# A change to a kernel

A Trainium2 kernel in Tile. Each change is traced through the code before it is run; then its result is given, and at the end why.

## The inputs

From the reference program:

~~~python
D_MODEL = 1024
BATCH = 1
SEQ = 256
DEPTH = 2
HEAD_DIM = 64
N_HEADS = D_MODEL // HEAD_DIM
MIX_WIDTH = N_HEADS * HEAD_DIM
N_MIXERS = 3
Q_BLOCK = 128
ROPE_THETA = 10000.0
EPS = 1e-6
NEG_INF = -1e30
BIG = 1e30
SCALE = HEAD_DIM ** -0.5
NSA_KV_HEADS = 4
NSA_CMP_LEN = 32
NSA_CMP_STRIDE = 16
NSA_SLC_LEN = 64
NSA_TOPK = 16
NSA_WINDOW = 512
NSA_Q_BLOCK = 64
A_IN = MIX_WIDTH + 6 * NSA_KV_HEADS * HEAD_DIM + 3 * N_HEADS + MIX_WIDTH
SWA_KV_HEADS = 2
SWA_WINDOW = 128
B_IN = MIX_WIDTH + 2 * SWA_KV_HEADS * HEAD_DIM + MIX_WIDTH
C_IN = 3 * MIX_WIDTH + N_HEADS + MIX_WIDTH
kernel_name = 'hybrid_nsa_swasink_fox_trunk'
_drawn_inputs = setup_inputs
def setup_inputs(seed: int = 0) -> dict:
    key = jax.random.key(seed)
    keys = iter(jax.random.split(key, 32))
    n_a, n_b, n_c = layer_counts()
    def nrm(shape, scale):
        return scale * jax.random.normal(next(keys), shape, jnp.float32)
    def gain(shape):
        return 1.0 + nrm(shape, 0.02)
    cmp_flat = NSA_CMP_LEN * HEAD_DIM
    return {
        'x': nrm((BATCH, SEQ, D_MODEL), 1.0),
        'positions': jnp.broadcast_to(jnp.arange(SEQ, dtype=jnp.int32), (BATCH, SEQ)),
        'norm_gains': gain((DEPTH, D_MODEL)),
        'a_w_in': nrm((n_a, D_MODEL, A_IN), D_MODEL ** -0.5),
        'a_q_gain': gain((n_a, HEAD_DIM)),
        'a_k_gain': gain((n_a, 3, HEAD_DIM)),
        'a_cmp_pos': nrm((n_a, 2, NSA_CMP_LEN, HEAD_DIM), 0.1),
        'a_cmp_w1': nrm((n_a, 2, cmp_flat, HEAD_DIM), cmp_flat ** -0.5),
        'a_cmp_w2': nrm((n_a, 2, HEAD_DIM, HEAD_DIM), HEAD_DIM ** -0.5),
        'a_w_out': nrm((n_a, MIX_WIDTH, D_MODEL), MIX_WIDTH ** -0.5),
        'b_w_in': nrm((n_b, D_MODEL, B_IN), D_MODEL ** -0.5),
        'b_q_gain': gain((n_b, HEAD_DIM)),
        'b_k_gain': gain((n_b, HEAD_DIM)),
        'b_sinks': nrm((n_b, N_HEADS), 0.5),
        'b_w_out': nrm((n_b, MIX_WIDTH, D_MODEL), MIX_WIDTH ** -0.5),
        'c_w_in': nrm((n_c, D_MODEL, C_IN), D_MODEL ** -0.5),
        'c_forget_bias': 4.0 + nrm((n_c, N_HEADS), 0.5),
        'c_q_gain': gain((n_c, HEAD_DIM)),
        'c_k_gain': gain((n_c, HEAD_DIM)),
        'c_w_out': nrm((n_c, MIX_WIDTH, D_MODEL), MIX_WIDTH ** -0.5),
    }
def setup_inputs(seed=0):
    import zlib
    import numpy as np
    out = dict(_drawn_inputs(seed))
    spreads = {}
    factors = {'norm_gains': 7.527,
     'a_q_gain': 8.0,
     'a_k_gain': 8.0,
     'a_cmp_pos': 4.287,
     'b_q_gain': 8.0,
     'b_k_gain': 8.0,
     'b_sinks': 62.347}
    for name, (base, spread) in spreads.items():
        noise = np.random.default_rng([zlib.crc32(name.encode()), seed]).standard_normal(out[name].shape)
        drawn = base * np.exp(spread * noise) if base else spread * noise
        out[name] = jnp.asarray(drawn.astype(out[name].dtype))
    for name, factor in factors.items():
        out[name] = (out[name] * factor).astype(out[name].dtype)
    return out
~~~

## The kernel

This version passes the check below.

~~~python
from contextlib import ExitStack
import numpy as np
import concourse.bass as bass
import concourse.tile as tile
from concourse import mybir
from concourse.masks import make_identity
from concourse._compat import with_exitstack
F32 = mybir.dt.float32
F32R = mybir.dt.float32r
BF = mybir.dt.bfloat16
I32 = mybir.dt.int32
AF = mybir.ActivationFunctionType
ALU = mybir.AluOpType
AX = mybir.AxisListType
PSUM = bass.MemoryType.PSUM
T = 256
D = 1024
HD = 64
NH = 16
EPS = 1e-6
NEG = -1e30
HP, HPZ, HPS, HPT, HPQ, HPF = 200, 200, 0, 100, 0, 0
RSC, QLO = 'p', 'd'
WPS = ('d', 'd', 'd', 'd', 'd', 'd', 'd', 'd', 'd')
PHASES = (4, 13, 23, 29, 37, 43, 49, 55)
PSC0 = 'dp'
PSC1 = 'pp'
PSL = 'pppd'
SQE = 'aaaa'
RSK, KLO = 'p', 'dp'
OZH, QHI, KHI = 'a', 'a', 'a'
KTM = 'pd'
ZE = 'dp'
OZL, RTE, SSE = 'd', 'p', 'd'
NQS, NW1, NWARM, NRAW, NWHL, NP, NPT = 2, 4, 13, 5, 5, 11, 3
TWO_PI_1 = 6.28125
TWO_PI_2 = float((np.float32(2 * np.pi - 6.28125).view(np.int32) & np.int32(-4096)).view(np.float32))
TWO_PI_3 = float(np.float32(2 * np.pi - 6.28125 - TWO_PI_2))
INV_2PI = float(np.float32(1.0 / (2 * np.pi)))
MAGIC = 12582912.0
PI_LOW = 3.1415925
class Pool:
    def __init__(self, eng):
        self.eng = eng
    def tensor_tensor(self, out, a, b, op):
        self.eng.tensor_tensor(out, a, b, op=op)
    def tensor_scalar(self, out, a, s0, s1, op0, op1=None):
        if op1 is None:
            s1, op1 = 1.0, ALU.mult
        self.eng.tensor_scalar(out, a, s0, s1, op0=op0, op1=op1)
    def memset(self, out, value):
        self.eng.memset(out, value)
    def tensor_copy(self, out, a):
        self.eng.tensor_scalar(out, a, 1.0, 1.0, op0=ALU.mult, op1=ALU.mult)
def swap_halves(ap, n):
    p, h, d = ap.ap
    return bass.AP(tensor=ap.tensor, offset=ap.offset + 32, ap=[list(p), list(h), [-32, 2], [1, 32]])
def halves(ap):
    return ap.rearrange("p n (a b) -> p n a b", a=2)
@with_exitstack
def tile_hybrid_trunk(ctx: ExitStack, tc: tile.TileContext, x, positions, norm_gains, a_w_in, a_cmp_pos,
                      a_cmp_w2, a_w_out, b_w_in, b_w_out, small, cmp_w1, out):
    nc = tc.nc
    pool = Pool(nc.gpsimd)
    ENG = {'d': nc.vector, 'p': pool}
    xd = x[0]
    outd = out[0]
    awi, awo, bwi, bwo = a_w_in[0], a_w_out[0], b_w_in[0], b_w_out[0]
    const = ctx.enter_context(tc.tile_pool(name="const", bufs=1))
    wpool = ctx.enter_context(tc.tile_pool(name="wpool", bufs=NWHL))
    work = ctx.enter_context(tc.tile_pool(name="work", bufs=2))
    ps_s = ctx.enter_context(tc.tile_pool(name="ps_s", bufs=2, space=PSUM))
    ps_t = ctx.enter_context(tc.tile_pool(name="ps_t", bufs=2, space=PSUM))
    ps_a = ctx.enter_context(tc.tile_pool(name="ps_a", bufs=1, space=PSUM))
    def bank(name, tag="s"):
        return ps_s.tile([128, 512], F32, name=name, tag=tag)
    def banks(name, tag="acc"):
        return [bank(f"{name}{h}", tag) for h in range(2)]
    def mm(o, l, r, start, stop):
        nc.tensor.matmul(o, lhsT=l, rhs=r, start=start, stop=stop)
    warm = work.tile([128, 256], BF, name="warm", tag="sq", bufs=1)
    nc.gpsimd.memset(warm, 0.0)
    def warm_up(n):
        pw = bank("pw", "acc")
        for i in range(n):
            mm(pw[:, 0:256], warm[:, 0:128], warm, True, True)
    def load_x(name):
        xt = work.tile([128, 2, D], F32, name=name, tag="big", bufs=1)
        for h in range(2):
            nc.sync.dma_start(xt[:, h], xd[h * 128:(h + 1) * 128, :])
        return [xt[:, h] for h in range(2)]
    nload, NLOW = [0], 4
    npt = [0]
    WHS = ('aap', 'a', 'aad', 'aad', 'a', 'a', 'a', 'a', 'a')
    PTE = 'a'
    def copy_to(eng, dst, src):
        if eng == 'a':
            nc.scalar.activation(dst, src, AF.Copy)
        else:
            ENG[eng].tensor_copy(dst, src)
    def load_raw(w, k0, nk, c0, n, step=None):
        raw = wpool.tile([128, nk, n], F32, name="wraw", tag="wraw", bufs=NRAW)
        for k in range(0, nk, step or nk):
            ks = slice((k0 + k) * 128, (k0 + k + (step or nk)) * 128)
            nc.sync.dma_start(raw[:, k:k + (step or nk)], w[ks, c0:c0 + n].rearrange("(k p) n -> p k n", p=128))
        return raw
    def split_w(raw, step=None):
        wh = wpool.tile(list(raw.shape), F32R, name="wh", tag="wh")
        wl = wpool.tile(list(raw.shape), F32R, name="wl", tag="wl")
        with tc.high_priority(offset=HP if nload[0] >= NLOW else 0):
            hp_ = WHS[sum(nload[0] >= n for n in PHASES)]
            for k in range(0, raw.shape[1], step or raw.shape[1]):
                ks = slice(k, k + (step or raw.shape[1]))
                copy_to(hp_[nload[0] % len(hp_)], wh[:, ks], raw[:, ks])
            pat = WPS[sum(nload[0] >= n for n in PHASES)]
            eng = pat[nload[0] % len(pat)]
            nload[0] += 1
            cut = {'d': raw.shape[1], 'p': 0, 'b': raw.shape[1] // 2}[eng]
            cuts = [(nc.vector, slice(0, cut)), (pool, slice(cut, raw.shape[1]))]
            if step:
                cuts = [((nc.vector, pool)[k >= cut], slice(k, k + 1)) for k in range(raw.shape[1])]
            for e_, ks in cuts:
                if ks.stop > ks.start:
                    e_.tensor_tensor(wl[:, ks], raw[:, ks], wh[:, ks].bitcast(F32), op=ALU.subtract)
        return wh, wl
    def load_w(w, k0, nk, c0, n):
        return split_w(load_raw(w, k0, nk, c0, n))
    xt0 = work.tile([128, 2, D], F32, name="x", tag="big", bufs=1)
    xh = [xt0[:, h] for h in range(2)]
    grows = work.tile([16, 128], F32, name="grows", tag="rt2")
    posi = const.tile([128, 2], I32, name="posi")
    sm = work.tile([128, 432], F32, name="sm", tag="zt", bufs=1)
    first_w = []
    FK = 1
    def early(c):
        if c in "abcd":
            h, n = "abcd".index(c) // 2, "abcd".index(c) % 2
            nc.sync.dma_start(xh[h][:, 512 * n:512 * n + 512], xd[128 * h:128 * h + 128, 512 * n:512 * n + 512])
        elif c == "g":
            nc.sync.dma_start(grows, norm_gains.rearrange("l (k p) -> (l k) p", p=128))
        elif c == "p":
            nc.sync.dma_start(posi, positions.rearrange("o (h p) -> p (o h)", p=128))
        elif c == "m":
            nc.sync.dma_start(sm, bass.AP(tensor=small.tensor, offset=small.offset, ap=[[0, 128], [1, 432]]))
        else:
            n = len(first_w)
            first_w.append(load_raw(awi, 2 * n, 2, 1024, 512, 1 if n < FK else None))
    for c in 'acgwbdmpww':
        early(c)
    warm_up(NWARM)
    ident0 = work.tile([128, 128], F32, name="ident0", tag="rt1")
    make_identity(nc, ident0)
    identr = const.tile([128, 128], F32R, name="identr")
    nc.vector.tensor_copy(identr, ident0)
    ident = identr.bitcast(F32)
    gT = const.tile([128, 16], F32, name="gT")
    pg = ps_t.tile([128, 16], F32, name="pg", tag="pt")
    nc.tensor.transpose(pg, grows, ident[0:16, 0:16])
    nc.vector.tensor_copy(gT, pg)
    mask = const.tile([128, 512], F32, name="mask")
    cmask = const.tile([128, 2, 16], F32, name="cmask")
    valid = const.tile([128, 1], F32, name="valid")
    hmask = const.tile([64, 4], F32, name="hmask")
    def make_masks():
        nc.gpsimd.memset(mask, 0.0)
        nc.gpsimd.memset(cmask, 0.0)
        for c in (128, 384):
            nc.gpsimd.affine_select(out=mask[:, c:c + 128], in_=mask[:, c:c + 128], pattern=[[-1, 128]],
                                    compare_op=ALU.is_ge, fill=NEG, base=0, channel_multiplier=1)
        nc.gpsimd.affine_select(out=mask[:, 0:128], in_=mask[:, 0:128], pattern=[[1, 128]], compare_op=ALU.is_gt, fill=NEG,
                                base=0, channel_multiplier=-1)
        nc.gpsimd.affine_select(out=cmask, in_=cmask, pattern=[[128, 2], [-16, 16]], compare_op=ALU.is_ge, fill=NEG,
                                base=-31, channel_multiplier=1)
        nc.gpsimd.memset(valid, 1.0)
        nc.gpsimd.affine_select(out=valid, in_=valid, pattern=[[0, 1]], compare_op=ALU.is_ge, fill=0.0, base=-31,
                                channel_multiplier=1)
        nc.gpsimd.memset(hmask, 0.5)
        nc.gpsimd.affine_select(out=hmask, in_=hmask, pattern=[[-16, 4]], compare_op=ALU.is_ge, fill=0.0, base=0,
                                channel_multiplier=1)
        nc.gpsimd.affine_select(out=hmask, in_=hmask, pattern=[[16, 4]], compare_op=ALU.is_ge, fill=0.0, base=15,
                                channel_multiplier=-1)
    halfpi = const.tile([128, 1], F32, name="halfpi")
    nc.gpsimd.memset(halfpi, float(np.pi / 2))
    mhalf = const.tile([128, 1], F32, name="mhalf")
    nc.gpsimd.memset(mhalf, -0.5)
    def rsqrt(dst, src, a, b):
        shape = list(src.shape)
        m = work.tile(shape, F32, name="rs_m", tag="rs_m")
        y = work.tile(shape, F32, name="rs_y", tag="rs_y")
        t = work.tile(shape, F32, name="rs_t", tag="rs_t")
        nc.vector.tensor_scalar(m, src, a, b, op0=ALU.mult, op1=ALU.add)
        nc.vector.tensor_scalar(t.bitcast(I32), m.bitcast(I32), 1, None, op0=ALU.logical_shift_right)
        nc.vector.tensor_scalar(y.bitcast(I32), t.bitcast(I32), -1.0, 1597463007.0, op0=ALU.mult, op1=ALU.add)
        for i in range(3):
            nc.vector.tensor_tensor(t, y, y, op=ALU.mult)
            nc.vector.scalar_tensor_tensor(t, t, -0.5, m, op0=ALU.mult, op1=ALU.mult)
            nc.vector.scalar_tensor_tensor(dst if i == 2 else y, t, 1.5, y, op0=ALU.add, op1=ALU.mult)
    def row_rsqrt(dst, s0, s1, a):
        ss = work.tile(list(dst.shape), F32, name="rs_h", tag="rs_h")
        nc.vector.tensor_tensor(ss, s0, s1, op=ALU.add)
        rsqrt(dst, ss, a, EPS)
    def split(hi, lo, src, first, second):
        copy_to(first, hi, src)
        ENG[second].tensor_tensor(lo, src, hi.bitcast(F32), op=ALU.subtract)
    GE = 'ad'
    def norm_transpose(xt, layer, hT, h, ns=(0, 1)):
        for n in ns:
            pt = ps_t.tile([128, 4, 128], F32, name="ptn", tag="pt")
            for k in range(4):
                nc.tensor.transpose(pt[:, k], xt[:, (4 * n + k) * 128:(4 * n + k + 1) * 128], ident)
            for k in range(4):
                kk = 4 * n + k
                gk = gT[:, 8 * layer + kk:8 * layer + kk + 1]
                hi = hT[:, 0, kk, h * 128:(h + 1) * 128]
                if GE[kk % len(GE)] == 'a':
                    nc.scalar.activation(hi, pt[:, k], AF.Copy, scale=gk)
                else:
                    nc.vector.tensor_scalar(hi, pt[:, k], gk, None, op0=ALU.mult)
                nc.vector.scalar_tensor_tensor(hT[:, 1, kk, h * 128:(h + 1) * 128], pt[:, k], gk, hi.bitcast(F32),
                                               op0=ALU.mult, op1=ALU.subtract)
    def spread(r):
        rows = work.tile([128, T], F32, name="rrows", tag="rrows", bufs=1)
        ones = work.tile([128, 128], F32, name="ones", tag="rt2")
        nc.vector.memset(ones, 1.0)
        pr = ps_t.tile([128, T], F32, name="pr", tag="pt")
        for h in range(2):
            dg = work.tile([128, 128], F32, name="dg", tag="rt1")
            nc.vector.tensor_scalar(dg, ident, r[:, h:h + 1], None, op0=ALU.mult)
            mm(pr[:, h * 128:(h + 1) * 128], ones, dg, True, True)
        nc.scalar.activation(rows, pr, AF.Copy)
        return rows
    def proj(acc, hT, h, w, nk, k0):
        wh, wl = w
        for k in range(nk):
            hh = hT[:, 0, k0 + k, h * 128:(h + 1) * 128]
            hl = hT[:, 1, k0 + k, h * 128:(h + 1) * 128]
            for i, (s, m) in enumerate(((hh, wh), (hh, wl), (hl, wh))):
                mm(acc, s, m[:, k, :], k0 + k == 0 and i == 0, k0 + k == 7 and i == 2)
    def sumsq(dst, ps, n, r):
        sq = work.tile([128, n, HD], F32, name="sq", tag="sq", bufs=1)
        nc.scalar.activation(sq, ps, AF.Square, scale=r)
        ENG[SSE].tensor_reduce(dst, sq, axis=AX.X, op=ALU.add)
    def rope_terms(ps, n, h, tab, eng='d'):
        t1 = work.tile([128, n, HD], F32, name="rt1", tag="rt1")
        t2 = work.tile([128, n, HD], F32, name="rt2", tag="rt2")
        if tab is None:
            c = trig0[:, h, 2, None, None, :].to_broadcast([128, n, 2, 32])
            s = trig0[:, h, None, 0:2, :].to_broadcast([128, n, 2, 32])
        else:
            c = halves(tabc[:, h, tab:tab + 1]).to_broadcast([128, n, 2, 32])
            s = halves(tabs[:, h, tab:tab + 1]).to_broadcast([128, n, 2, 32])
        nc.vector.tensor_tensor(halves(t1), halves(ps), c, op=ALU.mult)
        ENG[eng].tensor_tensor(halves(t2), swap_halves(ps, n), s, op=ALU.mult)
        return t1, t2
    def dup(ap, n):
        return ap[:, :, None, :].to_broadcast([128, n, 2, HD])
    def heads(ap):
        return ap.rearrange("p (n d) -> p n d", d=HD)
    def q_prep(pss, tab, qTs, h0, rf, nrq):
        ssq = work.tile([128, 2, 8], F32, name="qssq", tag="qssq")
        ts = [rope_terms(pss[h], 8, h, tab, 'd') for h in range(2)]
        for h in range(2):
            sumsq(ssq[:, h], pss[h], 8, rf[:, h:h + 1])
        for h in range(2):
            t1, t2 = ts[h]
            ENG[RTE].tensor_tensor(t1, t1, t2, op=ALU.add)
            qs = work.tile([128, 8, 2, HD], F32R, name="qs", tag="qs", bufs=NQS)
            split(qs[:, :, 0, :], qs[:, :, 1, :], t1, QHI, QLO)
            for b in range(2):
                pt = ps_t.tile([128, 4, 128], F32R, name="ptq", tag="pt")
                for i in range(4):
                    nc.tensor.transpose(pt[:, i], qs[:, 4 * b + i].rearrange("p a d -> p (a d)"), identr)
                nc.scalar.activation(qTs[h][:, h0 + 4 * b:h0 + 4 * b + 4, :], pt, AF.Copy)
        root = work.tile([128, 2, 8], F32, name="qr", tag="qr")
        pool.tensor_scalar(ssq, ssq, 1.0, HD * EPS, op0=ALU.mult, op1=ALU.add)
        pool.tensor_tensor(root, ssq, mhalf[:, :, None].to_broadcast([128, 2, 8]), op=ALU.pow)
        pool.tensor_scalar(nrq[:, :, h0:h0 + 8], root, -1.0, 1.0, op0=ALU.mult, op1=ALU.mult)
    def k_prep(pss, ng, tab, kt, c0, rf):
        ssq = work.tile([128, 2, ng], F32, name="kssq", tag="kssq")
        r = work.tile([128, 2, ng], F32, name="kr", tag="kr")
        for h in range(2):
            sumsq(ssq[:, h], pss[h], ng, rf[:, h:h + 1])
        ts = [rope_terms(pss[h], ng, h, tab, 'd') for h in range(2)]
        rsqrt(r, ssq, 1.0 / HD, EPS)
        for h in range(2):
            t1, t2 = ts[h]
            ENG[RTE].tensor_tensor(t1, t1, t2, op=ALU.add)
            ENG[RSK].tensor_tensor(t1, t1, r[:, h, :, None].to_broadcast([128, ng, HD]), op=ALU.mult)
            kp = work.tile([128, 2, ng, 2, HD], F32R, name="kp", tag="qs", bufs=NQS)
            for part in range(2):
                ks = kp[:, part]
                if part == 0:
                    if KHI == 'a':
                        nc.scalar.activation(ks, dup(t1, ng), AF.Copy)
                    else:
                        for a in range(2):
                            ENG[KHI].tensor_copy(ks[:, :, a], t1)
                else:
                    for a in range(2):
                        ENG[KLO[a]].tensor_tensor(ks[:, :, a], t1, kp[:, 0, :, a].bitcast(F32), op=ALU.subtract)
                pt = ps_t.tile([128, ng, 128], F32R, name="ptk", tag="pt")
                for g in range(ng):
                    nc.tensor.transpose(pt[:, g], ks[:, g].rearrange("p a d -> p (a d)"), identr)
                nc.scalar.activation(kt[:, part, :, c0[h]:c0[h] + 128], pt, AF.Copy)
    def z_gate(hT, wd, c0, zt, g, rows):
        pz = ps_a.tile([128, 2, T], F32, name="pz", tag="pz")
        for c in range(2):
            w = load_w(wd, 0, 8, c0 + 128 * (2 * g + c), 128)
            for k in range(8):
                sh, sl = w[0][:, k, :], w[1][:, k, :]
                for i, (s, m) in enumerate(((sh, hT[:, 0, k]), (sh, hT[:, 1, k]), (sl, hT[:, 0, k]))):
                    mm(pz[:, c], s, m, c == 0 and k == 0 and i == 0, c == 1 and k == 7 and i == 2)
        th = work.tile([128, 2, T], F32, name="zth", tag="zth", bufs=1)
        with tc.high_priority(offset=HPZ):
            zg = zt[:, 2 * g:2 * g + 2, :]
            nc.vector.tensor_tensor(zg, pz, rows[:, None, :].to_broadcast([128, 2, T]), op=ALU.mult)
            nc.scalar.activation(th, zg, AF.Tanh, scale=0.5)
            if ZE[g % len(ZE)] == 'd':
                nc.vector.scalar_tensor_tensor(zg, th, 1.0, zg, op0=ALU.add, op1=ALU.mult)
            else:
                nc.gpsimd.tensor_scalar(th, th, 1.0, 1.0, op0=ALU.add, op1=ALU.mult)
                nc.gpsimd.tensor_tensor(zg, th, zg, op=ALU.mult)
    def blocks2(ap):
        return ap.rearrange("p (b t) -> p b t", b=2)
    def scores(p, s, mk, nr, floor, nm, total):
        nc.vector.tensor_tensor_reduce(out=p, in0=s, in1=mk, scale=nr, scalar=floor, op0=ALU.add, op1=ALU.min,
                                       accum_out=nm)
        nc.scalar.activation(p, p, AF.Exp, scale=-1.0, bias=nm, accum_out=total)
    def finish_unit(po, zt, h, g4, oz):
        if g4 == 3 and h == 1 and 1:
            zs = zt[:, 6:8, 128:256]
            hi, lo = oz[:, 0, 6:8, :], oz[:, 1, 6:8, :]
            of = work.tile([128, 2, 128], F32, name="of", tag="of")
            nc.vector.scalar_tensor_tensor(hi, po, 0.5, zs, op0=ALU.mult, op1=ALU.mult)
            nc.vector.scalar_tensor_tensor(of, po, 0.5, zs, op0=ALU.mult, op1=ALU.mult)
            nc.vector.tensor_tensor(lo, of, hi.bitcast(F32), op=ALU.subtract)
            return
        of = work.tile([128, 2, 128], F32, name="of", tag="of")
        nc.vector.scalar_tensor_tensor(of, po, 0.5, zt[:, 2 * g4:2 * g4 + 2, h * 128:(h + 1) * 128], op0=ALU.mult,
                                       op1=ALU.mult)
        split(oz[:, 0, 2 * g4:2 * g4 + 2, :], oz[:, 1, 2 * g4:2 * g4 + 2, :], of, OZH, OZL)
    def pv(po, blocks, first):
        for i, (v, ptb) in enumerate(blocks):
            pr = ptb.rearrange("p (a b) t -> p a b t", b=2)
            for par in range(2):
                mm(po[64 * par:64 * par + 64], v, pr[:, :, par, :], first and i == 0, i == len(blocks) - 1)
    def transpose_p(srcs):
        pt = ps_t.tile([128, 4, 128], F32, name="ptp", tag="pt")
        for i, s in enumerate(srcs):
            nc.tensor.transpose(pt[:, i], s, ident)
        sb = work.tile([128, 4, 128], F32, name="ptsb", tag="ptsb", bufs=NPT)
        with tc.high_priority(offset=HPT):
            copy_to(PTE[npt[0] % len(PTE)], sb, pt)
            npt[0] += 1
        return sb
    def out_proj(oz, w, xt, sq_out, last):
        ws = {}
        pys = [banks("pya", "acc"), banks("pyb", "s")]
        acc = [[pys[n][h] for n in range(2)] for h in range(2)]
        KM = 3
        if last:
            tail = ps_a.tile([128, 256], F32, name="tail", tag="pz")
        order = [(kk, n, h) for n in range(2) for kk in range(KM) for h in range(2)]
        order += [(kk, n, h) for h in range(2) for n in range(2) for kk in range(KM, 4)]
        for kk, n, h in order:
            if (kk, n) not in ws:
                ws[kk, n] = load_w(w, 2 * kk, 2, 512 * n, 512)
            wh, wl = ws[kk, n]
            for k in range(2):
                sh, sl = oz[h][:, 0, 2 * kk + k, :], oz[h][:, 1, 2 * kk + k, :]
                if last and h == 1 and n == 1:
                    continue
                for i, (s, m) in enumerate(((sh, wh), (sh, wl), (sl, wh))):
                    mm(acc[h][n], s, m[:, k, :], kk == 0 and k == 0 and i == 0, kk == 3 and k == 1 and i == 2)
            if last and h == 1 and n == 1:
                for q in range(2):
                    for k in range(2):
                        sh, sl = oz[h][:, 0, 2 * kk + k, :], oz[h][:, 1, 2 * kk + k, :]
                        for i, (s, m) in enumerate(((sh, wh), (sh, wl), (sl, wh))):
                            mm(tail if q else acc[h][n][:, 0:256], s, m[:, k, 256 * q:256 * q + 256],
                               kk == 0 and k == 0 and i == 0, kk == 3 and k == 1 and i == 2)
            if kk == 3:
                sl_ = slice(512 * n, 512 * (n + 1))
                if last:
                    for c0, c1, src in (((512, 768, acc[h][n][:, 0:256]), (768, 1024, tail)) if h == 1 and n == 1
                                        else ((512 * n, 512 * n + 512, acc[h][n]),)):
                        nc.vector.tensor_tensor(xt[h][:, c0:c1], src, xt[h][:, c0:c1], op=ALU.add)
                        nc.sync.dma_start(outd[h * 128:(h + 1) * 128, c0:c1], xt[h][:, c0:c1])
                else:
                    nc.vector.tensor_tensor(xt[h][:, sl_], acc[h][n], xt[h][:, sl_], op=ALU.add)
                    sq = work.tile([128, 512], F32, name="xsq", tag="sq", bufs=1)
                    nc.scalar.activation(sq, xt[h][:, sl_], AF.Square, accum_out=sq_out[:, n, h:h + 1])
    hT = work.tile([128, 2, 8, T], F32R, name="hT", tag="hT", bufs=1)
    r0 = const.tile([128, 2], F32, name="r0")
    r0h = const.tile([128, 2], F32, name="r0h")
    r1 = const.tile([128, 2], F32, name="r1")
    nrq0 = const.tile([128, 2, NH], F32, name="nrq0")
    nrq1 = const.tile([128, 2, NH], F32, name="nrq1")
    with tc.high_priority(offset=1000):
        for n in range(2):
            for h in range(2):
                norm_transpose(xh[h], 0, hT, h, (n,))
    def row_factors():
        sq = work.tile([128, 2, D], F32, name="x2", tag="oz")
        s2 = work.tile([128, 4], F32, name="ss2", tag="sqs")
        for h in range(2):
            for n in range(2):
                xs, so = xh[h][:, 512 * n:512 * n + 512], s2[:, 2 * h + n:2 * h + n + 1]
                if SQE[2 * h + n] == 'a':
                    nc.scalar.activation(sq[:, h, 512 * n:512 * n + 512], xs, AF.Square, accum_out=so)
                else:
                    nc.vector.tensor_tensor_reduce(out=sq[:, h, 512 * n:512 * n + 512], in0=xs, in1=xs, scale=1.0,
                                                   scalar=0.0, op0=ALU.mult, op1=ALU.add, accum_out=so)
        row_rsqrt(r0, s2[:, 0:4:2], s2[:, 1:4:2], 1.0 / D)
        nc.vector.tensor_scalar(r0h, r0, 0.5, None, op0=ALU.mult)
    rows0 = []
    sinks = const.tile([128, NH], F32, name="sinks")
    kgain0 = const.tile([64, HD], F32, name="kgain0")
    posf = const.tile([128, 2], F32, name="posf")
    trig0 = const.tile([128, 2, 3, 32], F32, name="trig0")
    tabc = const.tile([128, 2, 6, HD], F32, name="tabc")
    tabs = const.tile([128, 2, 6, HD], F32, name="tabs")
    nsink = const.tile([128, NH], F32, name="nsink")
    def rope_tables(cp):
        trig = cp.tile([128, 2, 3, 32], F32, name="trig")
        gains = sm[:, 0:384].rearrange("p (g d) -> p g d", d=HD)
        inv_freq = sm[:, 384:416]
        eng = ENG['p']
        nc.vector.tensor_copy(posf, posi)
        ang = work.tile([128, 2, 32], F32, name="ang", tag="rt1")
        for h in range(2):
            eng.tensor_scalar(ang[:, h], inv_freq, posf[:, h:h + 1], None, op0=ALU.mult)
        kf = work.tile([128, 2, 32], F32, name="kf", tag="rt2")
        tm = work.tile([128, 2, 32], F32, name="tm", tag="rt1")
        eng.tensor_scalar(kf, ang, INV_2PI, MAGIC, op0=ALU.mult, op1=ALU.add)
        eng.tensor_scalar(kf, kf, -MAGIC, None, op0=ALU.add)
        for c in (TWO_PI_1, TWO_PI_2, TWO_PI_3):
            eng.tensor_scalar(tm, kf, -c, None, op0=ALU.mult)
            eng.tensor_tensor(ang, tm, ang, op=ALU.add)
        eng.tensor_scalar(ang, ang, PI_LOW, -PI_LOW, op0=ALU.min, op1=ALU.max)
        aba = work.tile([128, 2, 32], F32, name="aba", tag="rt2")
        nc.scalar.activation(trig[:, :, 1, :], ang, AF.Sin)
        nc.vector.scalar_tensor_tensor(aba, ang, -1.0, ang, op0=ALU.mult, op1=ALU.max)
        nc.scalar.activation(trig[:, :, 2, :], aba, AF.Sin, bias=halfpi, scale=-1.0)
        eng.tensor_scalar(trig[:, :, 0, :], trig[:, :, 1, :], -1.0, None, op0=ALU.mult)
        for h in range(2):
            nc.vector.tensor_scalar(trig0[:, h], trig[:, h], r0[:, h:h + 1], None, op0=ALU.mult)
        for lo, hi, tr in ((0, 4, trig0), (4, 6, trig)):
            for h in range(2):
                nc.gpsimd.tensor_tensor(halves(tabc[:, h, lo:hi]), halves(gains[:, lo:hi]),
                                        tr[:, h, 2, None, None, :].to_broadcast([128, hi - lo, 2, 32]), op=ALU.mult)
                nc.gpsimd.tensor_tensor(halves(tabs[:, h, lo:hi]), swap_halves(gains[:, lo:hi], hi - lo),
                                        tr[:, h, None, 0:2, :].to_broadcast([128, hi - lo, 2, 32]), op=ALU.mult)
        pool.tensor_copy(sinks, sm[:, 416:432])
        pool.tensor_scalar(nsink, sm[:, 416:432], -1.0, None, op0=ALU.mult)
        pool.tensor_copy(kgain0, sm[0:64, 64:128])
    kt = work.tile([128, 2, 4, 528], F32R, name="kt", tag="big", bufs=1)
    vv = const.tile([128, 2, 2, 4, HD], F32, name="vv", tag="vv")
    gate = const.tile([128, 2, 3, NH], F32, name="gate")
    vbd = const.tile([64, 4, 4, HD], F32, name="vbd", tag="vbd")
    K_SLC, K_WIN = (144, 0), (272, 400)
    qTs = [work.tile([128, NH, 128], F32R, name=f"qT{h}", tag="qT") for h in range(2)]
    def queries(n):
        acc = banks("aq")
        for kk in range(4):
            w = load_w(awi, 2 * kk, 2, 512 * n, 512)
            for h in range(2):
                proj(acc[h], hT, h, w, 2, 2 * kk)
        q_prep([heads(acc[h]) for h in range(2)], 0, qTs, 8 * n, r0, nrq0)
    with tc.tile_pool(name="cmp", bufs=1) as cp:
        w2 = cp.tile([128, HD], F32, name="w2")
        posr = cp.tile([16, 2, 128], F32, name="posr", tag="hr")
        ktv = [cp.tile([128, 5, 272], F32, name=f"ktv{i}") for i in range(2)]
        for i in range(2):
            ENG[KTM[i]].memset(ktv[i], 0.0)
        acc = banks("akc")
        for kk in range(4):
            w = split_w(first_w[kk], 1 if kk < FK else None) if kk < len(first_w) else load_w(awi, 6, 2, 1024, 512)
            for h in range(2):
                proj(acc[h], hT, h, w, 2, 2 * kk)
        for c in 'mrt':
            {'r': row_factors, 't': lambda: rope_tables(cp), 'm': make_masks, 's': lambda: rows0.append(spread(r0))}[c]()
        nc.sync.dma_start(w2, a_cmp_w2[0].rearrange("i e d -> (i e) d"))
        nc.sync.dma_start(posr, a_cmp_pos[0].rearrange("i (j a) d -> j i (a d)", a=2))
        for i in range(2):
            pp = ps_t.tile([128, 16], F32, name="pp", tag="pt")
            nc.tensor.transpose(pp, posr[:, i], ident[0:16, 0:16])
            nc.vector.tensor_copy(ktv[i][:, 4, 0:32:2], pp)
        for h in range(2):
            kd = cp.tile([128, 2, 4, 2, HD], F32, name="kd", tag="kd", bufs=1)
            kc = acc[h][:, 0:256].rearrange("p (g d) -> p g d", d=HD)
            vc = acc[h][:, 256:512].rearrange("p (g d) -> p g d", d=HD)
            t1, t2 = rope_terms(kc, 4, h, None, 'd')
            for a in range(2):
                pool.tensor_tensor(kd[:, 0, :, a, :], t1, t2, op=ALU.add)
            nc.scalar.activation(kd[:, 1], dup(vc, 4), AF.Copy, scale=r0[:, h:h + 1])
            for i in range(2):
                pt = ps_t.tile([128, 4, 128], F32, name="ptc", tag="pt")
                for g in range(4):
                    nc.tensor.transpose(pt[:, g], kd[:, i, g].rearrange("p a d -> p (a d)"), ident)
                nc.scalar.activation(ktv[i][0:64, 0:4, 128 * h:128 * h + 128], pt[0:64], AF.Copy)
                s = 1 - h
                nc.scalar.activation(ktv[i][64:128, 0:4, 128 * h + s - 1:128 * h + 127], pt[64:128, :, s:128],
                                     AF.Copy)
        w1 = []
        def load_w1():
            w1.append(work.tile([128, 2, 16, HD], F32, name="w1", tag="zt", bufs=1))
            nc.sync.dma_start(w1[0], cmp_w1)
        def keys_selected():
            acc = banks("aks", "s")
            for kk in range(4):
                w = load_w(awi, 2 * kk, 2, 1536, 512)
                for h in range(2):
                    proj(acc[h], hT, h, w, 2, 2 * kk)
            k_prep([heads(acc[h][:, 0:256]) for h in range(2)], 4, 2, kt, K_SLC, r0)
            for h in range(2):
                nc.scalar.activation(vv[:, 0, h], acc[h][:, 256:512].rearrange("p (g d) -> p g d", d=HD), AF.Copy,
                                     scale=r0[:, h:h + 1])
        def keys_window():
            acck = banks("akw")
            for k0 in (0, 4):
                w = load_w(awi, k0, 4, 2048, 256)
                for h in range(2):
                    proj(acck[h][:, 0:256], hT, h, w, 4, k0)
            accv = banks("avw", "s")
            for k0, nk in ((0, 3), (3, 3), (6, 2)):
                w = load_w(awi, k0, nk, 2304, 304)
                for h in range(2):
                    proj(accv[h][:, 0:304], hT, h, w, nk, k0)
            k_prep([heads(acck[h][:, 0:256]) for h in range(2)], 4, 3, kt, K_WIN, r0)
            for h in range(2):
                nc.scalar.activation(vv[:, 1, h], accv[h][:, 0:256].rearrange("p (g d) -> p g d", d=HD), AF.Copy,
                                     scale=r0[:, h:h + 1])
                gt = work.tile([128, 48], F32, name="gt", tag="gt", bufs=1)
                nc.scalar.activation(gt, accv[h][:, 256:304], AF.Tanh, scale=r0h[:, h:h + 1])
                nc.vector.tensor_scalar(gate[:, h].rearrange("p a b -> p (a b)"), gt, 0.5, 0.5, op0=ALU.mult, op1=ALU.add)
            nc.vector.tensor_scalar(gate[:, 0, 0, :], gate[:, 0, 0, :], valid, None, op0=ALU.mult)
        def compress():
            ph = bank("ph")[:, 0:80].rearrange("p (g c) -> p g c", c=16)
            for j in range(16):
                for i in range(2):
                    mm(ph[64 * i:64 * i + 64], w1[0][:, i, j, :], ktv[i][:, :, 2 * j:2 * j + 241:16], j == 0, j == 15)
            hb = cp.tile([128, 1], F32, name="hb")
            nc.vector.tensor_copy(hb, ph[:, 4, 0:1])
            hx = cp.tile([128, 4, 16], F32, name="hx")
            nc.vector.tensor_scalar(hx, ph[:, 0:4, :], hb, None, op0=ALU.add)
            hs = cp.tile([128, 4, 16], F32, name="hs")
            nc.vector.tensor_tensor(hs, hx, hx, op=ALU.mult)
            nc.vector.tensor_scalar(hs, hs, 0.044715, 1.0, op0=ALU.mult, op1=ALU.add)
            nc.vector.tensor_tensor(hs, hs, hx, op=ALU.mult)
            nc.scalar.activation(hs, hs, AF.Tanh, scale=float(np.sqrt(2.0 / np.pi)))
            nc.vector.scalar_tensor_tensor(hx, hs, 1.0, hx, op0=ALU.add, op1=ALU.mult)
            pk = bank("pk")[0:64, 0:HD]
            mm(pk, hx[0:64].rearrange("p g c -> p (g c)"), w2[0:64], True, True)
            kcm = cp.tile([64, HD], F32, name="kcm")
            kcs = cp.tile([64, HD], F32, name="kcs")
            ssq = cp.tile([64, 1], F32, name="cssq")
            r = cp.tile([64, 1], F32, name="cr")
            nc.scalar.activation(kcm, pk, AF.Copy, scale=0.5)
            nc.scalar.activation(kcs, kcm, AF.Square, accum_out=ssq)
            rsqrt(r, ssq, 1.0 / HD, EPS)
            nc.vector.scalar_tensor_tensor(kcm, kcm, r, kgain0, op0=ALU.mult, op1=ALU.mult)
            kp = cp.tile([64, 2, 2, HD], F32R, name="kp", tag="hr")
            kdup = kcm[:, None, :].to_broadcast([64, 2, HD])
            nc.vector.tensor_copy(kp[:, 0], kdup)
            nc.vector.tensor_tensor(kp[:, 1], kdup, kp[:, 0].bitcast(F32), op=ALU.subtract)
            pt = ps_t.tile([128, 2, 64], F32R, name="ptkc", tag="pt")
            for part in range(2):
                nc.tensor.transpose(pt[:, part], kp[:, part].rearrange("p a d -> p (a d)"), identr[0:64, 0:64])
            for part in range(2):
                nc.vector.tensor_copy(kt[:, part, :, 128:144], pt[:, part].rearrange("p (g c) -> p g c", c=16))
            hr = cp.tile([128, 4, 4, 16], F32, name="hr", tag="kd")
            nc.vector.tensor_copy(hr[64:128], hx[64:128, :, None, :].to_broadcast([64, 4, 4, 16]))
            pvc = bank("pvc")[0:64, 0:256].rearrange("p (g d) -> p g d", d=HD)
            for g in range(4):
                mm(pvc[:, g], hr[64:128, g].rearrange("p a b -> p (a b)"), w2[64:128], True, True)
            for a in range(4):
                nc.vector.tensor_scalar(vbd[:, :, a, :], pvc, hmask[:, a:a + 1], None, op0=ALU.mult)
        if not rows0:
            rows0.append(spread(r0))
        load_w1()
        for step in 'wsn':
            {'s': keys_selected, 'w': keys_window, 'n': compress, 'q': lambda: queries(0)}[step]()
    att = ctx.enter_context(tc.tile_pool(name="att", bufs=2))
    zt = work.tile([128, 8, T], F32, name="zt", tag="zt", bufs=1)
    ozs = [work.tile([128, 2, 8, 128], F32R, name=f"oz{h}", tag="oz") for h in range(2)]
    def zs0(g):
        z_gate(hT, awi, 2608, zt, g, rows0[0])
    def attend0(g):
        for h in range(2):
            qT, oz = qTs[h], ozs[h]
            nb = h + 1
            nm = att.tile([128, 4, 2], F32, name="nm", tag="nm", bufs=4)
            sums = att.tile([128, 4, 3], F32, name="sums", tag="sums", bufs=4)
            cs = att.tile([128, 4, 16], F32, name="cs", tag="cs")
            ps = []
            for i in range(4):
                hd = 4 * g + i
                nr = nrq0[:, h, hd:hd + 1]
                p = att.tile([128, 2, nb, 128], F32, name="p", tag="p", bufs=NP)
                ps.append(p)
                if h == 0:
                    s = bank("s0")
                    for part in range(2):
                        mm(s[:, 0:272], qT[:, hd, :], kt[:, part, g, 128:400], part == 0, part == 1)
                    nc.vector.scalar_tensor_tensor(cs[:, i, :], s[:, 0:16], nr, cmask[:, 0], op0=ALU.mult,
                                                   op1=ALU.subtract)
                    svs = [s[:, 16:144], s[:, 144:272]]
                    mks = [mask[:, 128:256]] * 2
                else:
                    svs, mks = [], [blocks2(mask[:, 128:384]), blocks2(mask[:, 256:512])]
                    for m in range(2):
                        s = bank(f"s{m + 1}")
                        w = (272, 256)[m]
                        for part in range(2):
                            mm(s[:, 0:w], qT[:, hd, :], kt[:, part, g, 272 * m:272 * m + w], part == 0, part == 1)
                        svs.append(s[:, 0:288].rearrange("p (b t) -> p b t", b=2)[:, :, 0:128] if m == 0
                                   else blocks2(s[:, 0:256]))
                        if m == 0:
                            nc.vector.scalar_tensor_tensor(cs[:, i, :], s[:, 128:144], nr, cmask[:, 1], op0=ALU.mult,
                                                           op1=ALU.subtract)
                for m in range(2):
                    pm = p[:, m, 0] if h == 0 else p[:, m]
                    scores(pm, svs[m], mks[m], nr, 3e38, nm[:, i, m:m + 1], sums[:, i, m + 1:m + 2])
            cm = att.tile([128, 4], F32, name="cm", tag="cm")
            nc.vector.tensor_reduce(cm, cs, axis=AX.X, op=ALU.min)
            nc.vector.tensor_tensor(cs, cs, cm[:, :, None].to_broadcast([128, 4, 16]), op=ALU.subtract)
            nc.scalar.activation(cs, cs, AF.Exp, scale=-1.0)
            nc.vector.tensor_reduce(sums[:, :, 0], cs, axis=AX.X, op=ALU.add)
            rg = att.tile([128, 4, 3], F32, name="rg", tag="rg")
            nc.vector.reciprocal(rg, sums)
            nc.vector.tensor_tensor(rg, rg, gate[:, h, :, 4 * g:4 * g + 4].rearrange("p m i -> p i m"), op=ALU.mult)
            nc.vector.tensor_tensor(cs, cs, rg[:, :, 0:1].to_broadcast([128, 4, 16]), op=ALU.mult)
            for i in range(4):
                for m in range(2):
                    pm = ps[i][:, m].rearrange("p b t -> p (b t)")
                    ENG[(PSC0, PSC1)[h][m]].tensor_scalar(pm, pm, rg[:, i, m + 1:m + 2], None, op0=ALU.mult)
            ptc = ps_t.tile([64, 128], F32, name="ptcs", tag="pt")
            nc.tensor.transpose(ptc, cs.rearrange("p a b -> p (a b)"), ident)
            pcs = att.tile([64, 128], F32, name="pcs", tag="pcs")
            nc.vector.tensor_copy(pcs, ptc)
            po = ps_a.tile([128, 2, 128], F32, name="po", tag="pa")
            for pr in range(2):
                mm(po[:, pr], vbd[:, g, :, :].rearrange("p a d -> p (a d)")[:, 128 * pr:128 * pr + 128], pcs,
                   pr == 0, False)
            blocks = []
            for m in range(2):
                for b in range(nb):
                    kb = (b, 1 - b)[m == 0] if h == 1 else 0
                    blocks.append((vv[:, m, kb, g, :], transpose_p([ps[i][:, m, b] for i in range(4)])))
            pv(po, blocks, False)
            finish_unit(po, zt, h, g, oz)
    for step in 'q0 z0 q1 a0 z1 a1 z2 a2 z3 a3'.split():
        {'q': queries, 'z': zs0, 'a': attend0}[step[0]](int(step[1:]))
    sqs = work.tile([128, 2, 2], F32, name="sqs1", tag="sqs")
    xh = load_x("x1")
    out_proj(ozs, awo, xh, sqs, False)
    hT = work.tile([128, 2, 8, T], F32R, name="hT1", tag="hT", bufs=1)
    with tc.high_priority(offset=200):
        for h in range(2):
            norm_transpose(xh[h], 1, hT, h)
    row_rsqrt(r1, sqs[:, 0], sqs[:, 1], 1.0 / D)
    for h in range(2):
        for tb in (tabc, tabs):
            pool.tensor_scalar(tb[:, h, 4:6], tb[:, h, 4:6], r1[:, h:h + 1], None, op0=ALU.mult)
    rows1 = spread(r1)
    kt1 = const.tile([128, 2, 2, T], F32R, name="kt1", tag="vbd")
    v1 = const.tile([128, 2, 2, HD], F32, name="v1", tag="vv")
    qTs = [work.tile([128, NH, 128], F32R, name=f"qTb{h}", tag="qT") for h in range(2)]
    def queries1(n):
        acc = banks("aqb")
        order = [(kk, h) for h in range(2) for kk in range(4)] if n == 0 else [(kk, h) for kk in range(4) for h in range(2)]
        ws = {}
        for kk, h in order:
            if kk not in ws:
                ws[kk] = load_w(bwi, 2 * kk, 2, 512 * n, 512)
            proj(acc[h], hT, h, ws[kk], 2, 2 * kk)
        q_prep([heads(acc[h]) for h in range(2)], 4, qTs, 8 * n, r1, nrq1)
    def keys1():
        acc = banks("akv1", "s")
        wk = [load_w(bwi, k0, 4, 1024, 256) for k0 in (0, 4)]
        for kk in range(2):
            for h in range(2):
                proj(acc[h][:, 0:256], hT, h, wk[kk], 4, 4 * kk)
        k_prep([heads(acc[h][:, 0:128]) for h in range(2)], 2, 5, kt1, (0, 128), r1)
        for h in range(2):
            nc.scalar.activation(v1[:, h], heads(acc[h][:, 128:256]), AF.Copy, scale=r1[:, h:h + 1])
    zt = work.tile([128, 8, T], F32, name="zt1", tag="zt", bufs=1)
    ozs = [work.tile([128, 2, 8, 128], F32R, name=f"ozb{h}", tag="oz") for h in range(2)]
    def zs1(u):
        z_gate(hT, bwi, 1280, zt, u, rows1)
    def attend1(u):
        for h in range(2):
            qT, oz = qTs[h], ozs[h]
            nb = h + 1
            g = u // 2
            nm = att.tile([128, 4], F32, name="nm1", tag="nm", bufs=4)
            sums = att.tile([128, 4], F32, name="sums1", tag="sums", bufs=4)
            es = att.tile([128, 4], F32, name="es", tag="es")
            ps = []
            per = 4 // nb
            for a in range(nb):
                s = bank("sb")
                sv = s.rearrange("p (c k) -> p c k", k=128 * nb)
                for i in range(per):
                    j = per * a + i
                    for part in range(2):
                        mm(sv[:, i], qT[:, 4 * u + j, :], kt1[:, part, g, 0:128 * nb], i == 0 and part == 0,
                           i == per - 1 and part == 1)
                for i in range(per):
                    j = per * a + i
                    p = att.tile([128, nb, 128], F32, name="pb", tag="p", bufs=NP)
                    scores(p.rearrange("p b t -> p (b t)"), sv[:, i], mask[:, 128:256] if h == 0 else mask[:, 0:256],
                           nrq1[:, h, 4 * u + j:4 * u + j + 1], nsink[:, 4 * u + j:4 * u + j + 1], nm[:, j:j + 1], sums[:, j:j + 1])
                    ps.append(p)
            nc.vector.tensor_tensor(es, sinks[:, 4 * u:4 * u + 4], nm, op=ALU.add)
            nc.scalar.activation(es, es, AF.Exp)
            rg = att.tile([128, 4], F32, name="rg1", tag="rg")
            nc.vector.tensor_tensor(rg, sums, es, op=ALU.add)
            nc.vector.reciprocal(rg, rg)
            for i in range(4):
                pm = ps[i].rearrange("p b t -> p (b t)")
                ENG[PSL[i]].tensor_scalar(pm, pm, rg[:, i:i + 1], None, op0=ALU.mult)
            po = ps_a.tile([128, 2, 128], F32, name="po1", tag="pa")
            pv(po, [(v1[:, b, g, :], transpose_p([ps[i][:, b] for i in range(4)])) for b in range(nb)], True)
            finish_unit(po, zt, h, u, oz)
    for step in 'q0 k0 z0 a0 q1 z1 a1 z2 a2 z3 a3'.split():
        {'q': queries1, 'k': lambda n: keys1(), 'z': zs1, 'a': attend1}[step[0]](int(step[1:]))
    out_proj(ozs, bwo, xh, None, True)
_INS = ['x', 'positions', 'norm_gains', 'a_w_in', 'a_cmp_pos', 'a_cmp_w2', 'a_w_out', 'b_w_in', 'b_w_out']
def kernel(**inputs):
    import numpy as _np
    import concourse.bacc as _bacc
    import concourse.tile as _tile
    from concourse import mybir as _mybir
    from concourse.bass_utils import run_bass_kernel_spmd as _run
    f32 = _np.float32
    g = _np.concatenate([_np.asarray(inputs['a_q_gain']), _np.asarray(inputs['a_k_gain'])[0],
                         _np.asarray(inputs['b_q_gain']), _np.asarray(inputs['b_k_gain'])], axis=0)
    inv_freq = (10000.0 ** (-_np.arange(32, dtype=_np.float64) * 2.0 / 64)).astype(f32)
    small = _np.concatenate([g.reshape(-1), inv_freq, _np.asarray(inputs['b_sinks']).reshape(-1)])[None]
    cmp_w1 = _np.asarray(inputs['a_cmp_w1'])[0].reshape(2, 16, 128, HD).transpose(2, 0, 1, 3)
    laid = {'small': small, 'cmp_w1': cmp_w1}
    nc = _bacc.Bacc("TRN2", target_bir_lowering=False, num_devices=1)
    arrays, args = {}, []
    for name in _INS + list(laid):
        a = _np.ascontiguousarray(laid[name] if name in laid else inputs[name])
        arrays[f"in_{name}_dram"] = a
        args.append(nc.dram_tensor(f"in_{name}_dram", a.shape, _mybir.dt.from_np(a.dtype), kind="ExternalInput").ap())
    out = nc.dram_tensor("out_0_dram", (1, T, D), F32, kind="ExternalOutput").ap()
    with _tile.TileContext(nc, schedule_with_timeline_sim=True) as tc:
        tile_hybrid_trunk(tc, *args, out)
    r = _run(nc, [arrays], core_ids=[0])
    return r.results[0]["out_0_dram"]
~~~

## The check

Each version is built for the chip and then run in the instruction-level simulator with its race detector on. The run must end, and the outputs must be finite and agree with the reference within bounds. A version can fail by a data race, a semaphore race, a deadlock, NaN or inf, wrong values, a read of memory that it has not written, or a refusal by the build. The simulator fills memory that was never written with NaN and refuses most reads of bytes that still belong to an earlier tile. Tile gives a tile its slot at its first write; tiles of one tag take their slots in the order in which the code first writes them, while other ready work may be reordered; a deadlock over slots is found when the kernel is built. The race detector takes semaphore waits and drains, with what follows from them, as order. Queue order serves between TensorE's matmuls and transposes, except in the row-tile case below; on another engine it does not order a compute instruction's write after an earlier compute instruction's read, whatever the distance. It also counts as data races, when nothing orders them, two engines on one PSUM bank and 32-partition quadrant, reads included; two matmuls from different row tiles of one tiling mode into one bank and quadrant; and two Pool instructions in which different Q7 cores both read or both write the same 16 partitions, the cores being counted from each operand's start partition. A wait on an engine's compute instruction covers its earlier compute instructions. Most reads of SBUF or PSUM bytes last written under another tensor's name are refused, padding included.

## Change 1, to the kernel above

~~~diff
--- before.py
+++ after.py
@@ -32,7 +32,7 @@
 KTM = 'pd'
 ZE = 'dp'
 OZL, RTE, SSE = 'd', 'p', 'd'
-NQS, NW1, NWARM, NRAW, NWHL, NP, NPT = 2, 4, 13, 5, 5, 11, 3
+NQS, NW1, NWARM, NRAW, NWHL, NP, NPT = 2, 4, 13, 5, 5, 11, 6
 TWO_PI_1 = 6.28125
 TWO_PI_2 = float((np.float32(2 * np.pi - 6.28125).view(np.int32) & np.int32(-4096)).view(np.float32))
 TWO_PI_3 = float(np.float32(2 * np.pi - 6.28125 - TWO_PI_2))
@@ -339,11 +339,11 @@
         nc.vector.scalar_tensor_tensor(of, po, 0.5, zt[:, 2 * g4:2 * g4 + 2, h * 128:(h + 1) * 128], op0=ALU.mult,
                                        op1=ALU.mult)
         split(oz[:, 0, 2 * g4:2 * g4 + 2, :], oz[:, 1, 2 * g4:2 * g4 + 2, :], of, OZH, OZL)
-    def pv(po, blocks, first):
-        for i, (v, ptb) in enumerate(blocks):
+    def pv(po, blocks, last):
+        for i, (v, ptb) in enumerate(reversed(blocks)):
             pr = ptb.rearrange("p (a b) t -> p a b t", b=2)
             for par in range(2):
-                mm(po[64 * par:64 * par + 64], v, pr[:, :, par, :], first and i == 0, i == len(blocks) - 1)
+                mm(po[64 * par:64 * par + 64], v, pr[:, :, par, :], i == 0, last and i == len(blocks) - 1)
     def transpose_p(srcs):
         pt = ps_t.tile([128, 4, 128], F32, name="ptp", tag="pt")
         for i, s in enumerate(srcs):
@@ -457,7 +457,11 @@
     kt = work.tile([128, 2, 4, 528], F32R, name="kt", tag="big", bufs=1)
     vv = const.tile([128, 2, 2, 4, HD], F32, name="vv", tag="vv")
     gate = const.tile([128, 2, 3, NH], F32, name="gate")
-    vbd = const.tile([64, 4, 4, HD], F32, name="vbd", tag="vbd")
+    vbd = const.tile([128, 4, 4, HD], F32, name="vbd", tag="vbd")
+    nc.gpsimd.memset(vbd[64:128], 0.0)
+    cwide = [const.tile([128, 8, 16], F32, name=f"cwide{i}") for i in range(2)]
+    for i in range(2):
+        nc.gpsimd.memset(cwide[i], 0.0)
     K_SLC, K_WIN = (144, 0), (272, 400)
     qTs = [work.tile([128, NH, 128], F32R, name=f"qT{h}", tag="qT") for h in range(2)]
     def queries(n):
@@ -575,7 +579,7 @@
             for g in range(4):
                 mm(pvc[:, g], hr[64:128, g].rearrange("p a b -> p (a b)"), w2[64:128], True, True)
             for a in range(4):
-                nc.vector.tensor_scalar(vbd[:, :, a, :], pvc, hmask[:, a:a + 1], None, op0=ALU.mult)
+                nc.vector.tensor_scalar(vbd[0:64, :, a, :], pvc, hmask[:, a:a + 1], None, op0=ALU.mult)
         if not rows0:
             rows0.append(spread(r0))
         load_w1()
@@ -592,7 +596,8 @@
             nb = h + 1
             nm = att.tile([128, 4, 2], F32, name="nm", tag="nm", bufs=4)
             sums = att.tile([128, 4, 3], F32, name="sums", tag="sums", bufs=4)
-            cs = att.tile([128, 4, 16], F32, name="cs", tag="cs")
+            cw = cwide[h]
+            cs = cw[:, 0:4]
             ps = []
             for i in range(4):
                 hd = 4 * g + i
@@ -635,20 +640,20 @@
                 for m in range(2):
                     pm = ps[i][:, m].rearrange("p b t -> p (b t)")
                     ENG[(PSC0, PSC1)[h][m]].tensor_scalar(pm, pm, rg[:, i, m + 1:m + 2], None, op0=ALU.mult)
-            ptc = ps_t.tile([64, 128], F32, name="ptcs", tag="pt")
-            nc.tensor.transpose(ptc, cs.rearrange("p a b -> p (a b)"), ident)
-            pcs = att.tile([64, 128], F32, name="pcs", tag="pcs")
+            ptc = ps_t.tile([128, 128], F32, name="ptcs", tag="pt")
+            nc.tensor.transpose(ptc, cw.rearrange("p a b -> p (a b)"), ident)
+            pcs = att.tile([128, 128], F32, name="pcs", tag="pcs")
             nc.vector.tensor_copy(pcs, ptc)
             po = ps_a.tile([128, 2, 128], F32, name="po", tag="pa")
-            for pr in range(2):
-                mm(po[:, pr], vbd[:, g, :, :].rearrange("p a d -> p (a d)")[:, 128 * pr:128 * pr + 128], pcs,
-                   pr == 0, False)
             blocks = []
             for m in range(2):
                 for b in range(nb):
                     kb = (b, 1 - b)[m == 0] if h == 1 else 0
                     blocks.append((vv[:, m, kb, g, :], transpose_p([ps[i][:, m, b] for i in range(4)])))
             pv(po, blocks, False)
+            for pr in range(2):
+                mm(po[:, pr], vbd[:, g, :, :].rearrange("p a d -> p (a d)")[:, 128 * pr:128 * pr + 128], pcs,
+                   False, pr == 1)
             finish_unit(po, zt, h, g, oz)
     for step in 'q0 z0 q1 a0 z1 a1 z2 a2 z3 a3'.split():
         {'q': queries, 'z': zs0, 'a': attend0}[step[0]](int(step[1:]))
~~~

### Trace

1. The hunks in order.
- `NPT` 3 to 6: slots of tag "ptsb" in `work` (SBUF).
- `pv`: blocks reversed; start flag `i == 0`; stop flag `last and i == len(blocks) - 1`; PSUM `po` (tag "pa").
- `vbd` grows to 128 partitions, GpSimd memset of 64:128; two new `cwide` tiles [128, 8, 16], zeroed, pool `const`.
- `compress` writes `vbd[0:64, :, a, :]`.
- `cs` becomes `cwide[h][:, 0:4]`; tag "cs" leaves `att`.
- `ptc` (tag "pt") and `pcs` become [128, 128]; the `vbd` matmuls move behind `pv`, flags `False, pr == 1`.

2. Does the extra SBUF fit? Growth per partition: a "ptsb" slot is 4 × 128 × 4 = 2048 B, so three more are 6144 B. `cwide` adds 2 × 512 = 1024 B. Tag "cs" frees 2 × 256 = 512 B. `vbd` stays 4096 B and `pcs` 512 B, since only the partition count changed. The growth is 7168 B while `cmp` is open and 6656 B while `att` is open. The base can be formed, so it is summed.

3. Pool `wpool`. The largest tile is 2 × 512 × 4 = 4096 B (also 8 × 128 and 4 × 256; 3 × 304 × 4 = 3648 is smaller). Tags wraw, wh, wl with 5 slots each: 15 × 4096 = 61440 B.

4. Pool `work`, after the change:
- sq 2048 (`[128, 8, 64]` f32, bufs=1)
- big 16896 (`kt`: 2 × 4 × 528 × 4)
- rt1 4096, rt2 4096
- zt 8192, hT 16384, rrows 1024
- qs 2 × 4096 = 8192, zth 2048, of 2048
- ptsb 6 × 2048 = 12288
- oz 2 × 8192 = 16384, qT 2 × 8192 = 16384
- gt 192
- small tags rs_m, rs_y, rs_t, rs_h, kssq, kr, sqs at 2 × 32 each = 448; qssq, qr at 2 × 64 each = 256

Running sum: 2048, 18944, 27136, 35328, 51712, 52736, 60928, 62976, 65024, 77312, 93696, 110080, 110272, 110976 B.

5. Pool `const`: identr 512, gT 64, mask 2048, cmask 128, nrq0 and nrq1 256, sinks 64, nsink 64, kgain0 256, trig0 768, tabc and tabs 6144, vv 4096, gate 384, vbd 4096, cwide 1024. Nine tiny tiles (posi, valid, hmask, halfpi, mhalf, r0, r0h, r1, posf) take 32 each = 288. The sum is 20192 B. The three lasting pools make 61440 + 110976 + 20192 = 192608 B.

6. The two pools that alternate; `cmp` closes before `att` opens.
- `cmp`: w2 256, hr 1024, ktv 2 × 5440 = 10880, trig 768, kd 4096, hx, hs, kcm, kcs 1024, three small tiles 96: 18144 B. Total 210752 B.
- `att`: tag "p" is `[128, 2, nb, 128]`, 2048 B at nb = 2, and NP = 11 gives 22528. pcs 1024, nm 128, sums 4 × 64 = 256, rg 128, cm 64, es 64: 24192 B. Total 216800 B.

7. The limit. The Trainium skill, "SBUF — State Buffer", gives 224 KiB active per partition, with about 208 KiB (212992 B) left after the 16 KiB DMA-descriptor scratch. The changed total of 216800 B is 3808 B over that figure.

The sum is checked against the passing code: 216800 − 6656 = 210144 B, which is 2848 B under 212992. That agrees with a kernel that built, and the free room is smaller than the 6656 B of growth. Rounding of the tiny tiles moves either total by a few hundred bytes only. The `cmp` phase fits with 2240 B to spare, so the shortfall comes at `att = ctx.enter_context(tc.tile_pool(name="att", bufs=2))`. The lines that set the limit are not printed. The kernel issues no GpSimd DMA, and if no scratch were held back the 229376 B would suffice.

8. Does `po` still accumulate correctly? The Trainium skill, "PSUM — Partial Sum Buffer", states that a first matmul clears the written-bits of the whole bank on the quadrants it writes, and that two groups on different quadrants are independent.
- g = 0, h = 0: two blocks. At i = 0, par = 0 writes partitions 0:64, 256 columns, with start, clearing quadrants 0 and 1. Par = 1 does the same for 2 and 3.
- i = 1 adds onto set bits. The `vbd` matmuls then write 128 partitions × 128 columns each, without start, onto set bits, and add.
- h = 1, up to g = 3: four blocks, same pattern.
- `attend1` passes `True`, so its flags equal the old ones.

Reversal only reorders a sum, and each pair `(v, ptb)` stays intact. The values hold up to rounding. Each group opens with start and ends with a stop on its last matmul; the second `vbd` matmul carries it in `attend0`.

9. Row tiles in bank "pa". The moved matmuls now contract over 128 partitions, as the `pv` matmuls do, so all share row tile 0. Queue order serves, and matmuls complete in program order as the Trainium skill, "TensorE: Matmul & The Clock Gate", states.

10. Slots of "ptsb". With the reversal the first `pv` matmul reads the last block, so all blocks must be live: 4 at h = 1 in `attend0`, 2 in `attend1`. Three slots would have formed a cycle, but six exceed four, so no deadlock arises here. Tag "pt" tiles are released by their copies, which do not depend on the `pv` of the same trip. `pcs` has two slots, and its reader sits in the same trip.

11. Who writes the new bytes?
- `cw[:, 4:8]` is written only by `nc.gpsimd.memset(cwide[i], 0.0)`. After the transpose, `pcs` rows 64:128 are zero.
- `vbd[64:128]` comes from its memset, and `vbd[0:64]` from `compress` for all four `a`.
- The added rows contribute 0 × 0, with no NaN.
- `cs` columns are rewritten each trip for i = 0 to 3. Trip g + 1 writes them after trip g's transpose read, an access to one tile that Tile orders with a semaphore.
- `ptc` is 512 B per partition, inside a bank, and `ident` is 128 × 128.

12. The Pool neighbours. `memset(vbd[64:128])` starts at partition 64, so its cores are counted from there. Its neighbours write `mhalf`, `cwide` and `ktv[0]`, which are different tiles. The stated rule concerns different cores on the same 16 partitions; whether it reaches disjoint bytes is open, so a race report is possible at most. No other Pool instruction touches `vbd`. `kt1` reuses tag "vbd" only after release and is written by ScalarE.

13. Weighing. Accumulation flags, slots and initialisation close in steps 8 to 11. The possible Pool race in step 12 would only be met at run time. The space shortfall of step 7 is met first, at the build, and does not depend on schedule: 216800 B are needed against about 212992 B. The doubt is the exact limit. The forecast is a refusal by the build for lack of SBUF at pool `att`.

Verdict before the run: the build refuses it (chance of passing: 17 in 100).

### Result

The version was refused by the build.

~~~text
ValueError: Not enough space for pool "att" with 23.625 kb per partition, max_allocated=0 in MemoryType.SB. There was 19.75 kb per partition left
  Pool allocated at kernel.py:588
  line 757, in kernel: tile_hybrid_trunk(tc, *args, out)
~~~

## Trying a fix

Steps 6 and 7 found it: `att` needs 24192 B, the message's 23.625 kb; its 19.75 kb are 20224 B, so 3968 B lack. Step 10 needs only four "ptsb" slots; dropping two frees 4096 B. Step 12's partition-64 Pool memset, counted from 64, also needs aligned cores.

~~~diff
--- before.py
+++ after.py
@@ -33,5 +33,5 @@
 ZE = 'dp'
 OZL, RTE, SSE = 'd', 'p', 'd'
-NQS, NW1, NWARM, NRAW, NWHL, NP, NPT = 2, 4, 13, 5, 5, 11, 6
+NQS, NW1, NWARM, NRAW, NWHL, NP, NPT = 2, 4, 13, 5, 5, 11, 4
 TWO_PI_1 = 6.28125
 TWO_PI_2 = float((np.float32(2 * np.pi - 6.28125).view(np.int32) & np.int32(-4096)).view(np.float32))
@@ -459,5 +459,5 @@
     gate = const.tile([128, 2, 3, NH], F32, name="gate")
     vbd = const.tile([128, 4, 4, HD], F32, name="vbd", tag="vbd")
-    nc.gpsimd.memset(vbd[64:128], 0.0)
+    nc.gpsimd.memset(vbd, 0.0)
     cwide = [const.tile([128, 8, 16], F32, name=f"cwide{i}") for i in range(2)]
     for i in range(2):
~~~

Space left becomes 24320 B against 24192 B, a margin of 128 B. Four slots hold the four reversed blocks of `attend0` at h = 1, and `pv` needs no fifth before releasing them. The full `vbd` memset gives its cores the same partitions as its Pool neighbours; `compress` overwrites 0:64 afterwards in Tile's order. The thin margin and the exact slot count are the remaining risks. Chance of passing: 88 in 100.

The patched version passed the check.

The run confirms that 4096 B freed in `ptsb` suffice and that four slots do not deadlock; the patched version was not run on a chip. `NPT` = 4 cures the fault and gives up two of the three added slots. "also needs aligned cores" is unproven: no printed run reported a Pool race, and the memset hunk was not tested alone. It adds a write of `vbd[0:64]`, for which `compress` must wait.

## Why change 1 failed

The rule comes from the message: a pool must fit in the SBUF bytes per partition left by the pools still open. `att` stood in the original kernel too; there 2688 B of free room protected it, and the net growth of 6656 B used that up. The refusal says nothing of the memset at partition 64.

On a chip. The build refuses this version, so no program exists and nothing reaches a chip.

The trace in hindsight. Steps 6 and 7 decided it, and step 13 forecast the refusal at the right pool.

Step 7 rested on the unprinted limit, taken as 212992 B, while 192608 B plus the space left come to 212832 B. Its margins and that of `cmp` are therefore 160 B off:
- "3808 B over" is 3968 B.
- "2848 B under" is 2688 B.
- "2240 B to spare" for `cmp` is 2080 B.

The printed lines do not show where the 160 B go.

The doubt whether 229376 B were available is settled: the build's budget lies near 208 KiB. Step 12's possible Pool race stays open in the printed runs: the failing version was never simulated, and the patched version starts that memset at partition 0. Step 12 calls it open whether the rule reaches disjoint bytes; the check as printed names the same 16 partitions, not the same bytes, so different tiles do not exempt that memset. Step 10's cycle at three slots is not run either.

To carry over. When a change raises a tag's `bufs`, or adds or enlarges tiles, in a kernel near the SBUF budget, sum slot bytes × `bufs` over all pools open together and compare with about 208 KiB per partition. The refusal can name a pool opened later, not the one that grew.
